# A change to a kernel

A Trainium2 kernel in raw Bass. Each change is traced through the code before it is run; then its result is given, and at the end why.

## The inputs

From the reference program:

~~~python
D_MODEL = 1024
BATCH = 1
SEQ = 256
DEPTH = 2
ATTN_HEADS = 8
ATTN_HEAD_DIM = 64
ATTN_V_DIM = 2 * ATTN_HEAD_DIM
ATTN_WIDTH = ATTN_HEADS * ATTN_V_DIM
Q_BLOCK = 128
NUM_BUCKETS = 32
MAX_DISTANCE = 128
SSM_INNER = 2 * D_MODEL
SSM_HEAD_DIM = 64
SSM_HEADS = SSM_INNER // SSM_HEAD_DIM
SSM_GROUPS = 4
SSM_STATE = 128
SSM_CONV = 5
SSM_CHUNK = 128
SSM_CONV_CH = SSM_INNER + 2 * SSM_GROUPS * SSM_STATE
MOE_GROUPS = 4
MOE_EXPERTS_PER_GROUP = 8
MOE_EXPERTS = MOE_GROUPS * MOE_EXPERTS_PER_GROUP
MOE_TOPK = 2
MOE_FF = 512
MOE_BLOCK = 128
Q_COLS = ATTN_HEADS * 2 * ATTN_HEAD_DIM
K_COLS = ATTN_HEADS * 2 * ATTN_HEAD_DIM
V_COLS = ATTN_WIDTH
Z_COLS = SSM_INNER
XBC_COLS = SSM_CONV_CH
DT_COLS = 2 * SSM_HEADS
GATE_COLS = D_MODEL
SPLITS = list(np.cumsum([Q_COLS, K_COLS, V_COLS, Z_COLS, XBC_COLS, DT_COLS, GATE_COLS]))
IN_COLS = Q_COLS + K_COLS + V_COLS + Z_COLS + XBC_COLS + DT_COLS + 2 * GATE_COLS
RMS_EPS = 1e-6
_drawn_inputs = setup_inputs
def setup_inputs(seed: int = 0) -> dict:
    key = jax.random.key(seed)
    ks = jax.random.split(key, 26)
    f32 = jnp.float32
    L = DEPTH
    def nrm(k, shape, scale):
        return jax.random.normal(k, shape, f32) * scale
    dt0 = jnp.exp(jax.random.uniform(ks[9], (L, 2, SSM_HEADS), f32, math.log(1e-3), math.log(1e-1)))
    return {
        "x": nrm(ks[0], (BATCH, SEQ, D_MODEL), 1.0),
        "norm1_g": 1.0 + nrm(ks[1], (L, D_MODEL), 0.02),
        "w_in": nrm(ks[2], (L, D_MODEL, IN_COLS), D_MODEL ** -0.5),
        "qk_norm_g": 1.0 + nrm(ks[3], (L, 2, ATTN_HEAD_DIM), 0.02),
        "lambda_qk": nrm(ks[4], (L, 4, ATTN_HEAD_DIM), 0.1),
        "attn_head_norm_g": 1.0 + nrm(ks[5], (L, ATTN_V_DIM), 0.02),
        "rel_bias": nrm(ks[6], (NUM_BUCKETS, ATTN_HEADS), 0.5),
        "conv_w": nrm(ks[7], (L, SSM_CONV, SSM_CONV_CH), SSM_CONV ** -0.5),
        "conv_b": nrm(ks[8], (L, SSM_CONV_CH), 0.02),
        "dt_bias": dt0 + jnp.log(-jnp.expm1(-dt0)),
        "a_log": jnp.log(jax.random.uniform(ks[10], (L, 2, SSM_HEADS), f32, 1.0, 16.0)),
        "d_skip": 1.0 + nrm(ks[11], (L, SSM_HEADS), 0.1),
        "ssm_norm_g": 1.0 + nrm(ks[12], (L, SSM_INNER), 0.02),
        "w_attn_out": nrm(ks[13], (L, ATTN_WIDTH, D_MODEL), ATTN_WIDTH ** -0.5),
        "w_ssm_out": nrm(ks[14], (L, SSM_INNER, D_MODEL), SSM_INNER ** -0.5),
        "w_out": nrm(ks[15], (L, D_MODEL, D_MODEL), D_MODEL ** -0.5),
        "norm2_g": 1.0 + nrm(ks[16], (L, D_MODEL), 0.02),
        "w_router_group": nrm(ks[17], (L, D_MODEL, MOE_GROUPS), D_MODEL ** -0.5),
        "b_router_group": nrm(ks[18], (L, MOE_GROUPS), 0.01),
        "w_router_expert": nrm(ks[19], (L, D_MODEL, MOE_EXPERTS), D_MODEL ** -0.5),
        "b_router_expert": nrm(ks[20], (L, MOE_EXPERTS), 0.01),
        "w_exp_gate": nrm(ks[21], (L, MOE_EXPERTS, D_MODEL, MOE_FF), D_MODEL ** -0.5),
        "w_exp_up": nrm(ks[22], (L, MOE_EXPERTS, D_MODEL, MOE_FF), D_MODEL ** -0.5),
        "w_exp_down": nrm(ks[23], (L, MOE_EXPERTS, MOE_FF, D_MODEL), MOE_FF ** -0.5),
    }
def setup_inputs(seed=0):
    import zlib
    import numpy as np
    out = dict(_drawn_inputs(seed))
    spreads = {}
    factors = {'b_router_group': 3.927}
    for name, (base, spread) in spreads.items():
        noise = np.random.default_rng([zlib.crc32(name.encode()), seed]).standard_normal(out[name].shape)
        drawn = base * np.exp(spread * noise) if base else spread * noise
        out[name] = jnp.asarray(drawn.astype(out[name].dtype))
    for name, factor in factors.items():
        out[name] = (out[name] * factor).astype(out[name].dtype)
    return out
~~~

## The kernel

This version passes the check below. Parts that the changes do not touch are left out, as marked.

~~~python
from contextlib import ExitStack
import numpy as np
import concourse.bass as bass
from concourse import mybir
F32 = mybir.dt.float32
F32R = mybir.dt.float32r
BF16 = mybir.dt.bfloat16
I32 = mybir.dt.int32
ALU = mybir.AluOpType
ACT = mybir.ActivationFunctionType
AX = mybir.AxisListType.X
P = 128
D = 1024
DEPTH = 2
TT = 2
KD = D // P
COLS = 512
HEADS, HD = 8, 64
SSM_HEADS, SSM_GROUPS, STATE = 32, 4, 128
# ... lines 20 to 22 left out
EXPERTS, GROUPS, PER_GROUP, FF = 32, 4, 8, 512
CAP = 64
PAIRS = PER_GROUP // 2
ALL_PAIRS = EXPERTS // 2
HALF = 4 * 64
QUARTERS = 4
HALVES = EXPERTS // 4
PASSES = TT * P // CAP
BUCKETS = 32
LOGITS = GROUPS + EXPERTS
# ... lines 33 to 35 left out
EPS = 1e-6
BIG = 1e30
SHARED = 5 * SSM_HEADS + GROUPS + EXPERTS + 4 * HD
# ... lines 39 to 44 stand in the diff
FB = XB + 6
CHUNKS = 8
HIGHS = 4
SLOT = KD * COLS
XBC0 = 3 * D + INNER
DT0 = XBC0 + INNER + 2 * SSM_GROUPS * STATE
GA0 = DT0 + 2 * SSM_HEADS
GM0 = GA0 + D
XT = INNER // P
BC = 2 * SSM_GROUPS
CT = XT + BC
ATT = HEADS * TT
UNITS_SCAN = TT * SSM_GROUPS
FEED = (("v1", FB, -1, 5), ("ga", FB + 1, 5, 10), ("gm", FB + 2, 10, ATT))
REST = (FB + 3) * CHUNKS
def feed(i):
    return [(name, b, k) for name, b, lo, hi in FEED for k in range(CHUNKS) if lo + k * (hi - lo) // CHUNKS == i]
# ... lines 62 to 70 left out
def bucket_onehot():
    width = 2 * TT * P
    oh = np.zeros((BUCKETS, width), np.float32)
# ... lines 74 to 83 stand in the diff
    f = [(("hT", k), 4 + k % 4) for k in range(KD)]
    for b in range(PB):
# ... lines 86 to 115 left out
        for name, _, k in feed(i):
# ... lines 117 to 163 left out
def chunk_use():
    table, used = [], 0
# ... lines 166 to 184 left out
    for key, bank in fills:
# ... lines 186 to 194 left out
    def __init__(self, layer, unit=None, group=None):
        self.layer, self.unit, self.group = layer, unit, group
# ... lines 197 to 199 left out
class Signal:
    def __init__(self, sem, mixer, unit, step=1, credit=0):
        self.sem, self.mixer, self.unit, self.step, self.credit = sem, mixer, unit, step, credit
    def at(self, ph, k):
        v = k * self.step + self.credit
        if ph.unit is not None:
            return self.sem, v + ph.unit * (self.unit * self.step)
        return self.sem, v + ph.layer * (self.mixer * self.step)
    def up(self, ph):
        ph.made[self] = ph.made.get(self, 0) + 1
        return self.sem, self.step
    def made(self, ph):
        return self.at(ph, ph.made[self])
def encoder(nc, x, columns, shared, w_router, w_dt, w_mix, rel_bias, w_exp_gate, w_exp_up, w_exp_down, out):
# ... lines 214 to 217 left out
    with ExitStack() as ctx:
        def sb(name, shape, dt=F32):
            return ctx.enter_context(nc.sbuf_tensor(name, shape, dt))
        def sig(name, mixer, unit, step=1, credit=0):
            return Signal(ctx.enter_context(nc.semaphore(name)), mixer, unit, step, credit)
# ... lines 223 to 230 left out
        def region(words):
            at = top[0]
            top[0] += words
            return at
        def view(at, *shape, dt=F32):
            n = int(np.prod(shape))
            views[0] += 1
            v = nc.alloc_sbuf_tensor_at(f"view{views[0]}", [P, n], dt, offset=at_bytes + 4 * at)[:, :]
            if len(shape) == 2:
                return v.rearrange("p (a b) -> p a b", b=shape[1])
            if len(shape) == 3:
                return v.rearrange("p (a b c) -> p a b c", b=shape[1], c=shape[2])
# ... lines 243 to 257 stand in the diff
        hTl = view(slot_at[3], KD, TT * P, dt=F32R)
        high = view(slot_at[3] + 2048, HIGHS, COLS, dt=F32R)
        Z = view(slot_at[4], TT, INNER)
        BCT = view(slot_at[5], BC, TT * P)
        Btok = view(slot_at[5] + 2048, TT, SSM_GROUPS * STATE)
        qkn = view(slot_at[5] + 3072, TT, COLS)
        ybuf = view(slot_at[5] + 3072, 2, COLS)
        hTh = view(r_h, KD, TT * P, dt=F32R)
        XN = view(r_xn, TT, D)
# ... lines 267 to 284 stand in the diff
        XNh = view(r_w, TT, D, dt=F32R)
        mgTh, mgTl = (view(r, KD, TT * P, dt=F32R) for r in (r_xn, r_w))
        sq = view(r_w, 2 * D)
        acc = view(r_w, 3, TT * P)
        us = view(r_w + 768, 3, TT * P)
        lg = view(r_w, 2, 2, TT * P)
# ... lines 291 to 297 stand in the diff
        M = view(r_m, GH, P)
        Lms = [view(r, 4 * P) for r in r_lm]
        dtwh, dtwl = (view(r, KD, 2 * SSM_HEADS, dt=F32R) for r in r_lm)
        r_dtw, r_dtm = region(KD * 2 * SSM_HEADS), region(5 * TT * 2 * SSM_HEADS)
# ... lines 302 to 304 left out
        S2 = [view(r, TT, HALF, dt=F32R) for r in (r_dtm, r_rt)]
        assert top[0] == WORDS
        stb = sb("stb", [P, COLS])
# ... lines 308 to 314 stand in the diff
        identb = sb("identb", [P, P], BF16)
        pick = sb("pick", [3 * SSM_HEADS, SSM_HEADS], BF16)
# ... lines 317 to 321 left out
        dec = sb("dec", [P, EXPERTS])
        maskh = sb("maskh", [P, TT, EXPERTS], BF16)
        onesb = sb("onesb", [P, P], BF16)
        lamc = sb("lamc", [P, 2, DEPTH])
        rel = sb("rel", [BUCKETS, HEADS])
# ... lines 327 to 342 left out
        parts = Mt[:, 256:448].bitcast(BF16).rearrange("p (c d s h) -> p c d s h", c=TT, d=2, s=3)
# ... lines 344 to 351 left out
        rk = sb("rk", [P, TT, EXPERTS])
        gw = sb("gw", [P, TT, EXPERTS])
        sb_logit = sb("logit", [P, TT, LOGITS + PADS])
        l40 = sb("in_group", [P, TT, EXPERTS + PADS])
        top8 = sb("top8", [P, 2, TT, 8])
        needles = sb("needles", [P, 2, TT, 8])
        found_g = view(r_rt, TT, GROUPS + PADS)
        found_e = view(r_rt + 64, TT, EXPERTS + PADS)
        flag = sb("flag", [P, 1], I32)
        gcol = sb("gcol", [P, 1])
# ... lines 362 to 372 stand in the diff
        def in_layers(name, *how, **more):
            return [sig(f"{name}_{i}", *how, **more) for i in range(DEPTH)]
        over_filled = list(zip(*(in_layers(f"over_filled{b}", 0, UNIT_FILLS[b], credit=1) for b in range(8))))
        over_drained = list(zip(*(in_layers(f"over_drained{b}", 0, UNIT_FILLS[b], credit=1) for b in range(8))))
        over_loaded = list(zip(*(in_layers(f"over_loaded{s}", 0, PAIRS, step=16) for s in range(6))))
# ... lines 378 to 380 left out
        over_yeh = in_layers("over_yeh", 0, 2 * PAIRS)
        high_ready = sig("high_ready", BLOCKS * CHUNKS, 0)
        low_ready = sig("low_ready", BLOCKS * CHUNKS, 0)
        chunk_used = sig("chunk_used", CHUNKS_COUNTED, 0)
        tile_high = sig("tile_high", 2 * KD + HEADS + XT, 0)
# ... lines 386 to 455 left out
        def drain(ph, *key):
            bank, _ = ph.plan(key)
            return drains(ph)[bank].up(ph)
        def out_of(ph, *key):
            bank, n = ph.plan(key)
            return drains(ph)[bank].at(ph, n)
# ... lines 462 to 470 stand in the diff
            eng.sem_inc(s_anchor, 1)
        def bank(ph, *key):
            return PS[:, ph.plan(key)[0], :]
        def weights(of, chunk):
            b, c = divmod(chunk, CHUNKS)
            if XB <= b < FB:
                return of[b % RING][:, 4 * (c % 2):4 * (c % 2) + 4, (c // 2) * P:(c // 2 + 1) * P]
            return of[b % RING][:, c, :]
# ... lines 479 to 484 left out
        def ds(i, n):
            return bass.ds(i, n) if not isinstance(i, int) else slice(i, i + n)
        def check_made(ph, signals):
            for name, s in signals.items():
                want = s.mixer if ph.unit is None else s.unit
                assert ph.made.get(s, 0) == want, (name, ph.made.get(s, 0), want)
        block = ctx.enter_context(nc.Block())
        @block.sync
        def _(sp):
# ... lines 494 to 500 left out
            def vectors(l, ph):
                def lr(a):
                    return a[ds(l, 1)]
                for dst, src in (
                    (bc[:, :], lr(shared).to_broadcast([P, SHARED])),
                    (wr[:, :, :].rearrange("p k c -> p (k c)"), lr(w_router).rearrange("a p c -> p (a c)")),
                ):
                    sp.dma_start(dst, src).then_inc(*small_in.up(ph))
            def step_weights(l, ph):
                def lr(a):
                    return a[ds(l, 1)]
                sp.dma_start(dtw[:, :, :].rearrange("p k c -> p (k c)"), lr(w_dt).rearrange("a p c -> p (a c)")
                             ).then_inc(*dtw_in.up(ph))
            def layer(l, last):
                ph = Phase(l)
# ... lines 516 to 544 stand in the diff
                for part in range(QUARTERS):
                    cols = slice(part * SLOT // QUARTERS, (part + 1) * SLOT // QUARTERS)
                    sp.dma_start(slot8[0].rearrange("p k c -> p (k c)")[:, cols], blocks[0][:, cols]
                                 ).then_inc(*first_loaded[part].up(ph))
                for i, src in enumerate(blocks):
                    if i == 0:
                        continue
                    if i < RING:
                        if l:
                            sp.wait_ge(*filled[4].at(ph, -1))
                    elif i - RING in (FB + 5, FB + 7):
                        sp.wait_ge(*chunk_used.at(ph, CHUNK_USE[(i - RING + 1) * CHUNKS - 1]))
                    else:
                        sp.wait_ge(*full(ph, *BLOCK_USE[i - RING]))
                    sp.dma_start(slot8[i % RING].rearrange("p k c -> p (k c)"), src).then_inc(*loaded[i % RING].up(ph))
# ... lines 560 to 562 left out
                    if l and i == RING - 1:
                        sp.wait_ge(*full(Phase(l - 1), "s", ALL_PAIRS - 1, 1, 1))
# ... lines 565 to 570 left out
                    if i == FB + 5:
                        sp.wait_ge(*out_of(ph, "sc", ATT - 1))
                        sp.wait_ge(*full(ph, "y", UNITS_SCAN - 1))
                        load(0, 0, 0)
                    if i == FB + 7:
                        sp.wait_ge(*full(ph, "gm", 1, 1))
# ... lines 577 to 587 left out
                load(0, 2, 1)
                load_guest(0)
                load(1, 0, 0)
                sp.wait_ge(*full(ph, "gT", KD - 1))
                load(1, 1, 1)
                sp.wait_ge(*full(ph, "wo", 0, 1))
                load(1, 0, 1)
                sp.wait_ge(*full(ph, "wo", 1, 1))
                load_guest(1)
                load(1, 1, 0)
                sp.wait_ge(*sumsq.at(ph, 19))
# ... lines 599 to 622 stand in the diff
                        if not last:
# ... lines 624 to 652 stand in the diff
                    sp.wait_ge(*before(ph, "g", j))
                    gate(ph, j, s)
# ... lines 655 to 660 left out
            def unit(ph):
                for j in range(PAIRS):
# ... lines 663 to 667 left out
            for n in range(2):
                for t in range(TT):
                    cols = slice(n * COLS, (n + 1) * COLS)
                    sp.wait_ge(*out_of(Phase(DEPTH - 1), "s", ALL_PAIRS - 1, t, n))
                    sp.dma_start(rows[:, t, cols], X[:, t, cols]).then_inc(s_out, 16)
            sp.wait_ge(s_out, 16 * 2 * TT)
        @block.tensor
        def _(pe):
# ... lines 676 to 720 left out
            def layer(l):
# ... lines 722 to 784 left out
                for c in range(CT + 3):
# ... lines 786 to 799 left out
                    if 0 <= e < XT + SSM_GROUPS:
                        src = us[:, e % 3, :] if e < XT else BCT[:, e - XT, :]
# ... lines 802 to 811 left out
                def decay_sums(i):
                    j, q = i // 2, i % 2
                    c, g = j // SSM_GROUPS, j % SSM_GROUPS
                    pe.wait_ge(*free(ph, "D", j, q))
# ... lines 816 to 827 left out
                    ins.then_inc(*fill(ph, "D", j, q))
# ... lines 829 to 849 left out
                for i in range(ATT + 2):
                    j, q = i // 2, i % 2
                    c, g = j // SSM_GROUPS, j % SSM_GROUPS
                    cs = slice(c * P, (c + 1) * P)
                    if i >= 2:
                        e = i - 2
                        h = e // 2
                        pe.wait_ge(*out_of(ph, "aT", e))
# ... lines 858 to 864 stand in the diff
                            decay_sums(i)
                            scores(i)
# ... lines 867 to 905 left out
                def both(name, n):
# ... lines 907 to 909 left out
                pe.wait_ge(*z_done.at(ph, UNITS_SCAN))
# ... lines 911 to 914 left out
                product(ph, both("ws", 0), FB + 5, 2, ymTh, ymTl, ahead=lambda k: pe.wait_ge(*out_of(ph, "mT", k)))
# ... lines 916 to 921 left out
                product(ph, both("wa", 0), FB + 9, 1, yaTh, yaTl, ahead=lambda k: pe.wait_ge(*out_of(ph, "yT", k)))
# ... lines 923 to 991 left out
            def put_back(ph, j, n):
# ... lines 993 to 995 left out
                for t in range(TT):
# ... lines 997 to 999 left out
                    pe.matmul(o, pick_t, yl, start=False, stop=True).then_inc(*fill(ph, "s", j, t, n))
            def first_pass(ph):
# ... lines 1002 to 1043 left out
                    ins.then_inc(*fill(ph, "G", j))
                for j in range(ALL_PAIRS):
# ... lines 1046 to 1059 stand in the diff
                                if j == 0 and kind == 0 and k == 5:
                                    pe.wait_ge(*sixth_loaded[e].at(ph, 1))
                                rows = (unused[e] if j == 0 and kind == 0 and k == 5
                                        else guests[e][:, k - KD + 2, :] if j == 0 and kind == 0 and k >= KD - 2
                                        else slot8[expert_block(j, kind, e)[1]][:, k, :])
                                ins = pe.matmul(bank(ph, name, j)[e * CAP:(e + 1) * CAP, :],
                                                xgT1[:, k, at + e * CAP:at + (e + 1) * CAP],
                                                rows, start=(k == 0), stop=(k == KD - 1))
                            if (j, kind, k) in ((0, 0, 0), (0, 0, 1), (0, 0, 3), (0, 0, 4), (0, 1, 3)):
                                ins.then_inc(*quarter_used.up(ph))
                        ins.then_inc(*fill(ph, name, j))
                        if kind == 0:
# ... lines 1072 to 1087 left out
                        gather(h + 1, 1)
                    pe.wait_ge(*out_of(ph, "hh", j))
                    def down(n, k):
                        for e in range(2):
                            ins = pe.matmul(PS[e * CAP:(e + 1) * CAP, 3 + n, :], hhT[:, k, e * CAP:(e + 1) * CAP],
                                            slot4[expert_block(j, 2, e)[1]][:, k, n * COLS:(n + 1) * COLS],
                                            start=(k == 0), stop=(k == FF // P - 1))
                        if k == FF // P - 1:
# ... lines 1096 to 1103 stand in the diff
                            for k in range(FF // P):
                                down(n, k)
                            if gathered(j):
                                gather(h + 1, 2 + n)
                    else:
                        for n in range(2):
# ... lines 1110 to 1116 stand in the diff
                                ins.then_inc(*quarter_used.up(ph))
                    if j == ALL_PAIRS // 2:
# ... lines 1119 to 1121 left out
                last = ALL_PAIRS - 1
# ... lines 1123 to 1137 left out
            def unit(ph):
# ... lines 1139 to 1149 left out
                for j in range(PAIRS):
                    for name, first in (("g", 4), ("u", 0)):
                        pe.wait_ge(*over_loaded[ph.layer][first].at(ph, j + 1))
                        pe.wait_ge(*over_loaded[ph.layer][first + 1].at(ph, j + 1))
# ... lines 1154 to 1194 left out
        def _(act):
# ... lines 1196 to 1199 left out
            def cast(ph, first, count):
                for chunk in range(first, first + count):
# ... lines 1202 to 1204 left out
                    elif b and c == 0:
                        act.wait_ge(*loaded[b % RING].at(ph, b // RING + (b % RING > 0)))
                    if chunk == REST + HIGHS:
                        act.wait_ge(*M_ready.at(ph, 2 * UNITS_SCAN))
                        act.wait_ge(*full(ph, "st", UNITS_SCAN - 1))
                    if chunk >= HIGHS:
                        act.wait_ge(*chunk_free(ph, chunk))
                    nc.scalar.activation(highs(chunk), weights(slot8, chunk), ACT.Copy).then_inc(*high_ready.up(ph))
# ... lines 1213 to 1216 left out
            def layer(l):
# ... lines 1218 to 1221 left out
                for i in range(2 * TT):
                    t, n = divmod(i, 2) if l == 0 else (i % 2, i // 2)
                    if l:
                        act.wait_ge(*out_of(Phase(l - 1), "s", ALL_PAIRS - 1, t, n))
# ... lines 1226 to 1239 left out
                def qk_out(b):
                    dst = qT if b < 2 else kT
# ... lines 1242 to 1247 left out
                for b in range(PB):
                    nxt = (b + 1) * CHUNKS
                    cast(ph, nxt, 2)
                    if b == 1:
                        act.wait_ge(*dtw_in.at(ph, 1))
                        nc.scalar.activation(dtwh.rearrange("p k h -> p (k h)"), dtw.rearrange("p k h -> p (k h)"),
                                             ACT.Copy).then_inc(*dtwh_ready.up(ph))
                    if b == 3:
                        act.wait_ge(*full(ph, "dtT"))
                        nc.scalar.activation(dts, bank(ph, "dtT")[0:2 * SSM_HEADS, 0:TT * P], ACT.Copy
                                             ).then_inc(*drain(ph, "dtT"))
                    for t in range(TT):
                        act.wait_ge(*full(ph, "p", b, t))
                        if b < 4:
                            if b:
                                act.wait_ge(*rs_in.at(ph, 1 + b))
# ... lines 1264 to 1270 stand in the diff
                                                 ACT.Silu).then_inc(*drain(ph, "p", b, t))
                        if b < PB - 1 or t == 0:
# ... lines 1273 to 1296 left out
                    if b == 7:
                        act.wait_ge(*full(ph, "cum"))
                        nc.scalar.activation(cumT.rearrange("p c d l -> p (c d l)"), PS[0:3 * SSM_HEADS, 6, :],
                                             ACT.Copy).then_inc(*drain(ph, "cum"))
                for c in range(CT + 3):
# ... lines 1302 to 1309 left out
                    if 0 <= e < CT:
# ... lines 1311 to 1313 left out
                        dst = us[:, e % 3, :] if e < XT else BCT[:, e - XT, :]
                        nc.scalar.activation(dst, acc[:, e % 3, :], ACT.Silu).then_inc(*u_ready.up(ph))
                    e = c - 3
                    if 0 <= e < XT + SSM_GROUPS:
                        dst = Xtok[:, :, e * P:(e + 1) * P] if e < XT else Btok[:, :, (e - XT) * P:(e - XT + 1) * P]
                        act.wait_ge(*full(ph, "xT", e))
                        nc.scalar.activation(dst, bank(ph, "xT", e)[:, 0:TT * P].rearrange("p (t c) -> p t c", t=TT),
                                             ACT.Copy).then_inc(*drain(ph, "xT", e))
                for i in range(ATT + 2):
# ... lines 1323 to 1330 left out
                    if i < ATT:
                        if i >= 2:
                            act.wait_ge(*M_ready.at(ph, i - 1))
                        act.wait_ge(*full(ph, "D", j, q))
# ... lines 1335 to 1343 left out
                        for c_ in range(TT if i == 0 else 0):
                            act.wait_ge(*full(ph, "cb", c_))
                            nc.scalar.activation(cbt[:, c_ * SSM_GROUPS:(c_ + 1) * SSM_GROUPS, :].rearrange("p g l -> p (g l)"),
                                                 bank(ph, "cb", c_), ACT.Copy).then_inc(*drain(ph, "cb", c_))
                    if 0 <= i - 1 < ATT:
# ... lines 1349 to 1352 left out
                        nc.scalar.activation(atT[:, e % 2, :], bank(ph, "aT", e)[:, 0:TT * P], ACT.Copy
# ... lines 1354 to 1360 left out
                        ins.then_inc(*p_ready.up(ph))
                    for name, b, k in (() if i else tuple(feed(-1))) + tuple(feed(i)):
# ... lines 1363 to 1369 stand in the diff
                    if i < ATT and q == 0:
                        act.wait_ge(*full(ph, "st", j))
                        if j:
                            act.wait_ge(*full(ph, "off", j - 1))
                        nc.scalar.activation(stb[:, :], bank(ph, "st", j), ACT.Copy).then_inc(*drain(ph, "st", j))
# ... lines 1375 to 1379 left out
                def sigmoid(name, to):
# ... lines 1381 to 1499 left out
            def rest(ph, j):
# ... lines 1501 to 1507 left out
                nc.scalar.activation(gcol[:, :], PS[:, 7, TT * P:TT * P + 1], ACT.Copy).then_inc(*drain(ph, "G", j))
# ... lines 1509 to 1523 left out
        def _(dve):
# ... lines 1525 to 1536 left out
            dve.wait_ge(s_const, 2 * DEPTH + 3)
# ... lines 1538 to 1549 left out
            def layer(l):
# ... lines 1551 to 1577 left out
                def rsqrt_by_column(count, width):
# ... lines 1579 to 1586 left out
                    for step in range(3):
                        to = r if step == 2 else y
# ... lines 1589 to 1679 left out
                for c in range(CT):
# ... lines 1681 to 1688 left out
                    for j in (0, 1, 3, 4):
                        o = j - 2
                        lo, hi = max(0, -o), TT * P - max(0, o)
# ... lines 1692 to 1696 left out
                for i in range(ATT + 2):
# ... lines 1698 to 1733 left out
                    if i < ATT:
                        Lm = Lms[i % 2]
                        dve.wait_ge(*L_ready.at(ph, i + 1))
                        v.tensor_tensor(Lm, PS[:, 5, :], Lm, ALU.add).then_inc(*drain(ph, "D", j, q))
# ... lines 1738 to 1751 left out
                        dve.wait_ge(*out_of(ph, "D", j, q))
# ... lines 1753 to 1767 left out
                def scan_gated(n):
                    for t in range(TT):
                        dve.wait_ge(*full(ph, "ws", n, t))
                        if n:
                            dve.wait_ge(*out_of(ph, "gm", 1, t))
# ... lines 1773 to 1781 left out
                for n in range(2):
                    for t in range(TT):
# ... lines 1784 to 1786 left out
                        if n:
                            dve.wait_ge(*out_of(ph, "ga", 1, t))
# ... lines 1789 to 1793 left out
                        v.tensor_tensor(m_, m_, sgm[n][:, t, :], ALU.add).then_inc(*mg_ready.up(ph))
# ... lines 1795 to 1817 left out
                gmax, v1, v2 = top8[:, 0, :, 0], top8[:, 1, :, 0], top8[:, 1, :, 1]
# ... lines 1819 to 1874 left out
                v.tensor_tensor(dd, v2, v1, ALU.subtract).then_inc(*soft.up(ph))
# ... lines 1876 to 1979 left out
        def _(pool):
# ... lines 1981 to 2081 left out
def blocked(w):
    n, rows, cols = w.shape
    b = w.reshape(n, rows // D, KD, P, cols // COLS, COLS).transpose(0, 4, 1, 3, 2, 5)
    return b.reshape(n, -1, P, KD * COLS)
def laid_out(inputs):
# ... lines 2087 to 2093 left out
    a["shared"] = np.concatenate([a[n].reshape(DEPTH, -1) for n in ("dt_bias", "a_log", "d_skip", "b_router_expert",
                                                                    "b_router_group", "lambda_qk")], axis=1)
    def rows_by_partition(w):
        return w.reshape(DEPTH, KD, P, -1).transpose(0, 2, 1, 3).reshape(DEPTH, P, -1)
# ... lines 2098 to 2100 left out
    main, ga, gm = (blocked(w) for w in (w_in[:, :, :DT0], w_in[:, :, GA0:GM0], w_in[:, :, GM0:]))
    wa, ws, wo = (blocked(a[n]) for n in ("w_attn_out", "w_ssm_out", "w_out"))
    parts = [main[:, 0:5], main[:, 6:10], main[:, 10:16], main[:, 5:6], ga[:, 0:1], gm[:, 0:1], ga[:, 1:], gm[:, 1:],
             ws, wa, wo]
# ... lines 2105 to 2112 stand in the diff
    import concourse.bacc as _bacc
    from concourse import mybir as _mybir
    from concourse.bass_utils import run_bass_kernel_spmd as _run
# ... lines 2116 to 2118 left out
    for name in _INS:
        a = _np.ascontiguousarray(inputs[name])
        arrays[f"in_{name}_dram"] = a
        args.append(nc.dram_tensor(f"in_{name}_dram", a.shape, _mybir.dt.from_np(a.dtype), kind="ExternalInput").ap())
    for i, (shape, dtype) in enumerate(_OUTS):
# ... lines 2124 to 2128 left out
~~~

## The check

Each version is built for the chip and then run in the instruction-level simulator with its race detector on. The run must end, and the outputs must be finite and agree with the reference within bounds. A version can fail by a data race, a semaphore race, a deadlock, NaN or inf, wrong values, a read of memory that it has not written, or a refusal by the build. The simulator fills memory that was never written with NaN and refuses most reads of bytes that still belong to an earlier tile.

## Change 1, to the kernel above

~~~diff
--- before.py
+++ after.py
@@ -39,6 +39,8 @@
 SLOTS = 10
 RING = 3
 ORDER = (7, 3, 6, 4, 5, 8, 1, 2, 0, 9)
+COUPLES = SLOTS // 2
+ALL_COUPLES = 3 * ALL_PAIRS
 BLOCKS = 28
 PB = 9
 XB = PB
@@ -74,10 +76,10 @@
     for j in range(width - 1):
         oh[int(bucket(np.array(TT * P - 1 - j))), j] = 1.0
     return oh
-def parts_of(n):
-    if n >= 6 * ALL_PAIRS - 6:
+def transfers_of(m):
+    if m >= ALL_COUPLES - 3:
         return 0
-    return {SLOTS: 5, SLOTS + 1: 5, SLOTS + 2: 2, SLOTS + 3: 2, SLOTS + 4: 2, SLOTS + 5: 2}.get(n, 1)
+    return 2 if m < COUPLES else {COUPLES: 5, COUPLES + 1: 2, COUPLES + 2: 2}.get(m, 1)
 def gathered(j):
     return j % 2 == 1 and j // 2 + 1 < HALVES
 def mixer_fills():
@@ -243,15 +245,20 @@
             if len(shape) == 4:
                 return v.rearrange("p (a b c d) -> p a b c d", b=shape[1], c=shape[2], d=shape[3])
             return v
-        slot_at = [region(SLOT) for _ in range(6)]
-        r_h, r_g, r_bt, r_m = region(2 * D), region(2 * D), region(HEADS * 384), region(1024)
-        slot_at += [r_h, r_bt]
+        r_bt, r_m = region(HEADS * 384), region(1024)
+        slot3 = region(SLOT)
+        r_h, r_g, slot4_ = region(2 * D), region(2 * D), region(SLOT)
+        slot5, r_q, r_k = region(SLOT), region(2 * D), region(2 * D)
+        slot1, slot2 = region(SLOT), region(SLOT)
+        r_v0, slot0, r_v1, r_x = region(D), region(SLOT), region(D), region(4 * D)
+        slot_at = [slot0, slot1, slot2, slot3, slot4_, slot5, r_h, r_bt, r_q, r_v1]
+        for first, second in zip(ORDER[::2], ORDER[1::2]):
+            assert slot_at[second] == slot_at[first] + SLOT
+        r_cbt, r_rt = region(UNITS_SCAN * P), region(8 * TT * EXPERTS)
+        r_lm = [region(4 * P) for _ in range(2)]
         X = view(region(2 * D), TT, D)
         r_xn = region(2 * D)
-        r_q, r_k, r_v, r_x = region(2 * D), region(2 * D), region(2 * D), region(4 * D)
-        r_cbt, r_rt = region(UNITS_SCAN * P), region(8 * TT * EXPERTS)
-        r_lm = [region(4 * P) for _ in range(2)]
-        slot_at += [r_q, r_v + D]
+        couples = [view(slot_at[first], 2, SLOT) for first in ORDER[::2]]
         slot8 = [view(a, KD, COLS) for a in slot_at]
         slot4 = [view(a, FF // P, D) for a in slot_at]
         low8 = [view(a, KD, COLS, dt=F32R) for a in slot_at[:RING]]
@@ -267,18 +274,18 @@
         YA = view(r_xn, TT, D)
         qT = view(r_q, HEADS, TT * P)
         kT = view(r_k, HEADS, TT * P)
-        V = view(r_v, TT, D)
+        V = [view(r, D) for r in (r_v0, r_v1)]
         yaTh, yaTl = (view(r, HEADS, TT * P, dt=F32R) for r in (r_q, r_k))
         S = view(r_q, TT, PER_GROUP * CAP, dt=F32R)
         XNl = view(r_xn, TT, D, dt=F32R)
         Sg = view(r_q + 1024, TT, PER_GROUP * CAP)
-        yeh, yel = (view(r_v + i * 2 * COLS, 2, COLS, dt=F32R) for i in range(2))
+        yeh, yel = (view(r, 2, COLS, dt=F32R) for r in (r_v0, r_v1))
         Xtok = view(r_x, TT, INNER)
         ymTh, ymTl = (view(r, XT, TT * P, dt=F32R) for r in (r_x, slot_at[5]))
         rowT = view(r_x + 3 * D, KD, TT * P)
         xgT = view(r_x, KD, PER_GROUP * CAP)
         xgT1 = view(r_x + 3 * D, KD, HALF)
-        yh, yl = (view(r_v + i * COLS, COLS, dt=F32R) for i in range(2))
+        yh, yl = (view(r_v0 + i * COLS, COLS, dt=F32R) for i in range(2))
         yh_end, yl_end = (view(r_x + 3 * D + i * COLS, COLS, dt=F32R) for i in range(2))
         BT = view(r_bt, HEADS, 384)
         r_w = region(2 * D)
@@ -291,7 +298,8 @@
         at_ = view(r_w + 1024, 2, TT * P)
         atT = view(r_w + 1536, 2, TT * P)
         ga0, gm0 = (view(r_g + i * 1024, TT, COLS) for i in range(2))
-        sga, sgm = ([view(r + n * 1024, TT, COLS) for n in range(2)] for r in (r_v, r_w))
+        sga = [view(r, TT, COLS) for r in (r_v0, r_v1)]
+        sgm = [view(r_w + n * 1024, TT, COLS) for n in range(2)]
         junk = view(r_q, 2 * D)
         cbt = view(r_cbt, UNITS_SCAN, P)
         high2 = view(r_cbt, HIGHS, COLS, dt=F32R)
@@ -308,7 +316,7 @@
         dts = stb[0:2 * SSM_HEADS, 0:TT * P]
         silug, hh = Lms
         unused = (stb[:, :], view(r_dtw, COLS))
-        guests = [view(r, 2, COLS) for r in (r_v, r_lm[0])]
+        guests = [view(r, 2, COLS) for r in (r_v0, r_lm[0])]
         hhT = stb.rearrange("p (k t) -> p k t", t=P)
         wr = sb("wr", [P, KD, GROUPS + EXPERTS])
         ident = sb("ident", [P, P])
@@ -362,11 +370,12 @@
         cmax = sb("cmax", [P, 1])
         filled = [sig(f"filled{b}", MIX_FILLS[b], 0, credit=1) for b in range(8)]
         drained = [sig(f"drained{b}", MIX_FILLS[b], 0, credit=1) for b in range(8)]
-        ring_loads = [len(range(s, BLOCKS, RING)) - (s == 0) if s < RING else 0 for s in range(SLOTS)]
+        ring_loads = [len(range(s, BLOCKS, RING)) - (s == 0) for s in range(RING)]
         first_loaded = [sig(f"first_loaded{i}", 1, 0, step=16) for i in range(QUARTERS)]
-        loaded = [sig(f"loaded{s}", ring_loads[s] + sum(parts_of(n) for n in range(ORDER.index(s), 6 * ALL_PAIRS, SLOTS)), 0,
-                      step=16) for s in range(SLOTS)]
-        tail_loaded = [[sig(f"tail_loaded{kind}_{i}", 2, 0, step=16) for i in range(QUARTERS)] for kind in (0, 1, 2)]
+        loaded = [sig(f"loaded{s}", ring_loads[s], 0, step=16) for s in range(RING)]
+        couple_loaded = [sig(f"couple_loaded{c}", sum(transfers_of(m) for m in range(c, ALL_COUPLES, COUPLES)), 0, step=16)
+                         for c in range(COUPLES)]
+        tail_loaded = [[sig(f"tail_loaded{kind}_{i}", 1, 0, step=16) for i in range(QUARTERS)] for kind in (0, 1, 2)]
         quarter_used = sig("quarter_used", 6, 0)
         guest_loaded = [sig(f"guest_loaded{e}", 1, 0, step=16) for e in range(2)]
         sixth_loaded = [sig(f"sixth_loaded{e}", 1, 0, step=16) for e in range(2)]
@@ -462,9 +471,10 @@
         def expert_block(j, kind, e):
             n = 6 * j + 2 * kind + e
             return n, ORDER[n % SLOTS]
-        def here(ph, j, kind, e):
-            n, slot = expert_block(j, kind, e)
-            return loaded[slot].at(ph, ring_loads[slot] + sum(parts_of(m) for m in range(n % SLOTS, n + 1, SLOTS)))
+        def here(ph, j, kind):
+            m = 3 * j + kind
+            c = m % COUPLES
+            return couple_loaded[c].at(ph, sum(transfers_of(i) for i in range(c, m + 1, COUPLES)))
         def all_passed(eng, of, ph):
             for b in range(8):
                 eng.wait_ge(*of[b].at(ph, of[b].mixer if ph.unit is None else of[b].unit))
@@ -516,29 +526,30 @@
                 def lr(a):
                     return a[ds(l, 1)]
                 blocks = [w_mix[ds(l * BLOCKS + b, 1)].rearrange("a p f -> p (a f)") for b in range(BLOCKS)]
+                def matrices(j, kind):
+                    w = (w_exp_gate, w_exp_up, w_exp_down)[kind][ds(l * ALL_PAIRS + j, 1)]
+                    return w.rearrange("a p (e f) -> p (a e) f", e=2)
                 def load(j, kind, e):
                     n, slot = expert_block(j, kind, e)
-                    src = (w_exp_gate, w_exp_up, w_exp_down)[kind][ds(l * EXPERTS + 2 * j + e, 1)]
-                    to = (slot4 if kind == 2 else slot8)[slot]
                     whole = SLOT - 3 * COLS if n < 2 else SLOT
-                    sp.dma_start(to.rearrange("p k f -> p (k f)")[:, 0:whole], src.rearrange("a p f -> p (a f)")[:, 0:whole]
-                                 ).then_inc(*loaded[slot].up(ph))
+                    sp.dma_start(couples[n // 2][:, e, 0:whole], matrices(j, kind)[:, e, 0:whole]
+                                 ).then_inc(*couple_loaded[n // 2].up(ph))
+                def load_couple(m):
+                    sp.dma_start(couples[m % COUPLES].rearrange("p e f -> p (e f)"),
+                                 matrices(m // 3, m % 3).rearrange("p e f -> p (e f)")
+                                 ).then_inc(*couple_loaded[m % COUPLES].up(ph))
                 def load_guest(e):
-                    src = w_exp_gate[ds(l * EXPERTS + e, 1)].rearrange("a p f -> p (a f)")[:, SLOT - 2 * COLS:]
-                    sp.dma_start(guests[e].rearrange("p k f -> p (k f)"), src).then_inc(*guest_loaded[e].up(ph))
+                    sp.dma_start(guests[e].rearrange("p k f -> p (k f)"), matrices(0, 0)[:, e, SLOT - 2 * COLS:]).then_inc(*guest_loaded[e].up(ph))
                 def load_sixth(e):
-                    src = w_exp_gate[ds(l * EXPERTS + e, 1)].rearrange("a p f -> p (a f)")[:, 5 * COLS:6 * COLS]
-                    sp.dma_start(unused[e], src).then_inc(*sixth_loaded[e].up(ph))
-                def load_part(n, part, parts, signal=None):
-                    load_rows(n, part * KD // parts, (part + 1) * KD // parts, signal)
-                def load_rows(n, lo, hi, signal=None):
-                    slot, cols = ORDER[n % SLOTS], slice(lo * COLS, hi * COLS)
-                    src = (w_exp_gate, w_exp_up, w_exp_down)[n % 6 // 2][ds(l * EXPERTS + 2 * (n // 6) + n % 2, 1)]
-                    to = (slot4 if n % 6 // 2 == 2 else slot8)[slot]
-                    sp.dma_start(to.rearrange("p k f -> p (k f)")[:, cols], src.rearrange("a p f -> p (a f)")[:, cols]
-                                 ).then_inc(*(signal or loaded[slot]).up(ph))
-                def used(n):
-                    j, kind = n // 6, n % 6 // 2
+                    sp.dma_start(unused[e], matrices(0, 0)[:, e, 5 * COLS:6 * COLS]).then_inc(*sixth_loaded[e].up(ph))
+                def load_part(m, part, parts, signal=None):
+                    load_rows(m, part * KD // parts, (part + 1) * KD // parts, signal)
+                def load_rows(m, lo, hi, signal=None):
+                    c, cols = m % COUPLES, slice(lo * COLS, hi * COLS)
+                    sp.dma_start(couples[c][:, :, cols], matrices(m // 3, m % 3)[:, :, cols]
+                                 ).then_inc(*(signal or couple_loaded[c]).up(ph))
+                def used(m):
+                    j, kind = m // 3, m % 3
                     return full(ph, *(("g", j), ("u", j), ("y2", j, 1))[kind])
                 if l:
                     sp.wait_ge(*filled[4].at(ph, -1))
@@ -599,24 +610,18 @@
                 for e in range(2):
                     load_sixth(e)
                 for i, (lo, hi) in enumerate(((5, 8), (0, 1), (1, 2), (2, 4), (4, 5))):
-                    if i:
-                        sp.wait_ge(*quarter_used.at(ph, i))
-                    for n in (SLOTS, SLOTS + 1):
-                        if i == 0:
-                            sp.wait_ge(*here(ph, 0, 0, n - SLOTS))
-                        load_rows(n, lo, hi)
+                    sp.wait_ge(*(quarter_used.at(ph, i) if i else here(ph, 0, 0)))
+                    load_rows(COUPLES, lo, hi)
                 for part in range(2):
                     sp.wait_ge(*(full(ph, "u", 0) if part else quarter_used.at(ph, 5)))
-                    for n in (SLOTS + 2, SLOTS + 3):
-                        load_part(n, part, 2)
+                    load_part(COUPLES + 1, part, 2)
                 for part in range(2):
                     sp.wait_ge(*(full(ph, "y2", 0, 1) if part else quarter_used.at(ph, 6)))
-                    for n in (SLOTS + 4, SLOTS + 5):
-                        load_part(n, part, 2)
-                for n in range(SLOTS + 6, 6 * ALL_PAIRS - 6):
-                    sp.wait_ge(*used(n - SLOTS))
-                    load(n // 6, n % 6 // 2, n % 2)
-                    if n == 2 * SLOTS:
+                    load_part(COUPLES + 2, part, 2)
+                for m in range(COUPLES + 3, ALL_COUPLES - 3):
+                    sp.wait_ge(*used(m - COUPLES))
+                    load_couple(m)
+                    if m == 2 * COUPLES:
                         sp.wait_ge(*flag_ready.at(ph, 1))
                         sp.sem_inc(s_anchor, 1)
                         over = sp.value_load(flag[0:1, 0:1], min_val=0, max_val=1)
@@ -624,29 +629,29 @@
                             channel_vectors(l + 1, Phase(l + 1))
                             vectors(l + 1, Phase(l + 1))
                 for kind in (0, 1, 2):
-                    first = 6 * (ALL_PAIRS - 1) + 2 * kind
-                    for n in (first, first + 1):
-                        sp.wait_ge(*used(n - SLOTS))
+                    m = ALL_COUPLES - 3 + kind
+                    sp.wait_ge(*used(m - COUPLES))
                     for part in range(QUARTERS):
-                        for n in (first, first + 1):
-                            load_part(n, part, QUARTERS, tail_loaded[kind][part])
-                check_made(ph, {f"loaded{s}": loaded[s] for s in range(SLOTS)})
+                        load_part(m, part, QUARTERS, tail_loaded[kind][part])
+                check_made(ph, {f"loaded{s}": loaded[s] for s in range(RING)}
+                           | {f"couple_loaded{c}": couple_loaded[c] for c in range(COUPLES)})
                 with sp.If(over > 0):
                     all_passed(sp, filled, ph)
                     with sp.Fori(1, PASSES) as b:
                         with sp.Fori(0, GROUPS) as g:
                             unit(Phase(l, (b - 1) * GROUPS + g, g))
                     all_passed(sp, over_drained[l], Phase(l, UNITS - 1))
-            def expert(ph, j, s):
-                return ds(ph.layer * EXPERTS + ph.group * PER_GROUP + (2 * j + s), 1)
+            def expert(w, ph, j, s):
+                both = w[ds(ph.layer * ALL_PAIRS + ph.group * PAIRS + j, 1)]
+                return both.rearrange("a p (e f) -> p (a e) f", e=2)[:, s, :]
             def gate(ph, j, s):
-                sp.dma_start(slot8[4 + s].rearrange("p k f -> p (k f)"), w_exp_gate[expert(ph, j, s)].rearrange("a p f -> p (a f)")
+                sp.dma_start(slot8[4 + s].rearrange("p k f -> p (k f)"), expert(w_exp_gate, ph, j, s)
                              ).then_inc(*over_loaded[ph.layer][4 + s].up(ph))
             def up(ph, j, s):
-                sp.dma_start(slot8[s].rearrange("p k f -> p (k f)"), w_exp_up[expert(ph, j, s)].rearrange("a p f -> p (a f)")
+                sp.dma_start(slot8[s].rearrange("p k f -> p (k f)"), expert(w_exp_up, ph, j, s)
                              ).then_inc(*over_loaded[ph.layer][s].up(ph))
             def down(ph, j, s):
-                sp.dma_start(slot4[2 + s].rearrange("p k f -> p (k f)"), w_exp_down[expert(ph, j, s)].rearrange("a p f -> p (a f)")
+                sp.dma_start(slot4[2 + s].rearrange("p k f -> p (k f)"), expert(w_exp_down, ph, j, s)
                              ).then_inc(*over_loaded[ph.layer][2 + s].up(ph))
             def pair(ph, j):
                 for s in range(2):
@@ -858,7 +863,7 @@
                         pe.wait_ge(*free(ph, "o", e))
                         for t in range(TT):
                             ins = pe.matmul(bank(ph, "o", e)[:, 0:P], atT[:, e % 2, t * P:(t + 1) * P],
-                                            V[:, t, h * P:(h + 1) * P], start=(t == 0), stop=(t == TT - 1))
+                                            V[t][:, h * P:(h + 1) * P], start=(t == 0), stop=(t == TT - 1))
                         ins.then_inc(*fill(ph, "o", e))
                     if i < ATT:
                         if i:
@@ -1046,14 +1051,13 @@
                     h, at = j // 2, (j % 2) * 2 * CAP
                     for kind, name in enumerate(("g", "u")):
                         if j < ALL_PAIRS - 1:
-                            pe.wait_ge(*here(ph, j, kind, 0))
-                            pe.wait_ge(*here(ph, j, kind, 1))
+                            pe.wait_ge(*here(ph, j, kind))
                         pe.wait_ge(*free(ph, name, j))
                         for k in range(KD):
                             if kind == 0 and j % 2 == 0 and k % 2 == 0:
                                 pe.wait_ge(*out_of(ph, "xg", h, k // 2))
                             if j == ALL_PAIRS - 1 and k % 2 == 0:
-                                pe.wait_ge(*tail_loaded[kind][k // 2].at(ph, 2))
+                                pe.wait_ge(*tail_loaded[kind][k // 2].at(ph, 1))
                             for e in range(2):
                                 if j == 0 and kind == 0 and k == KD - 2:
                                     pe.wait_ge(*guest_loaded[e].at(ph, 1))
@@ -1096,8 +1100,7 @@
                             ins.then_inc(*fill(ph, "y2", j, n))
                         return ins
                     if j < ALL_PAIRS - 1:
-                        for e in range(2):
-                            pe.wait_ge(*here(ph, j, 2, e))
+                        pe.wait_ge(*here(ph, j, 2))
                     if 0 < j < ALL_PAIRS - 1:
                         for n in range(2):
                             pe.wait_ge(*free(ph, "y2", j, n))
@@ -1110,7 +1113,7 @@
                             pe.wait_ge(*free(ph, "y2", j, n))
                         for k in range(FF // P):
                             if j:
-                                pe.wait_ge(*tail_loaded[2][k].at(ph, 2))
+                                pe.wait_ge(*tail_loaded[2][k].at(ph, 1))
                             for n in range(2):
                                 ins = down(n, k)
                             if j == 0 and k == 1:
@@ -1264,7 +1267,7 @@
                             nc.scalar.activation(sq[:, t * COLS:(t + 1) * COLS], bank(ph, "p", b, t), ACT.Square
                                                  ).then_inc(*sumsq.up(ph))
                         elif b == 4:
-                            nc.scalar.activation(V[:, t, 0:COLS], bank(ph, "p", b, t), ACT.Copy
+                            nc.scalar.activation(V[t][:, 0:COLS], bank(ph, "p", b, t), ACT.Copy
                                                  ).then_inc(*drain(ph, "p", b, t))
                         else:
                             nc.scalar.activation(Z[:, t, (b - 5) * COLS:(b - 4) * COLS], bank(ph, "p", b, t),
@@ -1363,7 +1366,7 @@
                         cast(ph, b * CHUNKS + k + HIGHS, 1)
                         if k == CHUNKS - 1:
                             for t in range(TT):
-                                dst = {"v1": V[:, t, COLS:], "ga": ga0[:, t, :], "gm": gm0[:, t, :]}[name]
+                                dst = {"v1": V[t][:, COLS:], "ga": ga0[:, t, :], "gm": gm0[:, t, :]}[name]
                                 act.wait_ge(*full(ph, name, 0, t))
                                 nc.scalar.activation(dst, bank(ph, name, 0, t), ACT.Copy
                                                      ).then_inc(*drain(ph, name, 0, t))
@@ -2105,8 +2108,8 @@
     a["w_mix"] = np.concatenate(parts, axis=1).reshape(DEPTH * BLOCKS, P, SLOT)
     for name in ("w_exp_gate", "w_exp_up", "w_exp_down"):
         w = a[name]
-        w = w.reshape(DEPTH * EXPERTS, w.shape[2] // P, P, w.shape[3]).transpose(0, 2, 1, 3)
-        a[name] = w.reshape(DEPTH * EXPERTS, P, SLOT)
+        w = w.reshape(DEPTH * ALL_PAIRS, 2, w.shape[2] // P, P, w.shape[3]).transpose(0, 3, 1, 2, 4)
+        a[name] = w.reshape(DEPTH * ALL_PAIRS, P, 2 * SLOT)
     return a
 def kernel(**inputs):
     import numpy as _np
~~~

### Trace

1. Hunks in order.
   - Constants: `COUPLES` = 5, `ALL_COUPLES` = 48.
   - `transfers_of(m)` replaces `parts_of(n)`.
   - Region block: reorders the SBUF regions, splits `r_v` into `r_v0` and `r_v1`, adds `couples`.
   - Views: `V` becomes a list; `yeh`/`yel`, `yh`/`yl`, `sga` and `guests[0]` are rebased.
   - Signals: `loaded` kept for 3 ring slots, `couple_loaded` added for 5 couples, `tail_loaded` total 2 to 1.
   - `here` loses its `e` argument.
   - SP: `matrices`, `load`, `load_couple`, `load_rows`, `used`, refill loops, tail, `check_made`, overflow `expert`.
   - PE: V operand, `here` and tail waits.
   - ACT: two V writes.
   - Host: pair-major expert weights.

2. Are the couples adjacent? `SLOT` is 8·512 = 4096 words. `ORDER` pairs as (7,3), (6,4), (5,8), (1,2), (0,9).
   - `r_bt` 3072 + `r_m` 1024 = 4096, then `slot3`.
   - `r_h` 2048 + `r_g` 2048, then `slot4_`.
   - `slot5`, then `r_q`. `slot1`, then `slot2`. `slot0`, then `r_v1`.
   The new assert holds for all five. Slot 8 is `r_q`+`r_k`, 4096 words. Slot 9 is `r_v1` (1024) plus the first 3072 words of `r_x`, just as `r_v + D` was. No region's total size changes (`r_v0`+`r_v1` = 2048), so `top[0] == WORDS` still holds.

3. Does any view run out of its region into a neighbour that has moved?
   - `rowT` and `xgT1` start at `r_x + 3 * D` with 2048 words: 1024 in `r_x` and 1024 beyond. The next region is `r_cbt`, 8·128 = 1024, as before.
   - `high2` at `r_cbt` takes 2048: `r_cbt` 1024 + `r_rt` 512 + `r_lm[0]` 512. These three are still allocated in that order.
   - `guests[1]` at `r_lm[0]` takes 1024, both `r_lm` regions, still adjacent.
   - `high` at `slot_at[3] + 2048` ends at 4096. `Btok`, `qkn` and `ybuf` end at 4096 in slot 5. `ymTh` fills `r_x`, `ymTl` slot 5.
   - `S`, `Sg`, `junk` stay in 2048 words of `r_q`; `XN`, `mgTh`, `XNl` in `r_xn`.
   Every printed spill meets the same neighbour. A few view lines are left out.

4. Do the rebased views overlap anything new? `V[t]` is 1024 words in `r_v0` or `r_v1`. `sga[n]`, `yeh` and `yel` are 1024 each, exactly the halves. `yh`, `yl` are 512 + 512 in `r_v0`; `guests[0]` is 1024 in `r_v0`. Previously the first half of `r_v` lay outside every slot and the second began slot 9. `r_v0` again lies outside every slot, and `r_v1` begins slot 9. Each alias therefore competes with the same load as before.

5. V operands. ACT writes `V[t][:, 0:COLS]` at b = 4 and `V[t][:, COLS:]` for `v1`, both [128,512] against a PSUM bank of that shape. PE reads `V[t][:, h * P:(h + 1) * P]`, [128,128] at base partition 0. Together the two writes cover all 1024 columns, and the waits around them are unchanged.

6. Data layout. `reshape(DEPTH * ALL_PAIRS, 2, rows // P, P, cols).transpose(0, 3, 1, 2, 4)` gives [pair, p, e, k, col], then [32, 128, 8192]. Gate: 8·512 = 4096 per expert; down: 4·1024 = 4096. `matrices(j, kind)` selects row `l*16 + j` and yields [128, 2, 4096]; the merged axis `a` has size 1. Slot n = 6j + 2·kind + e holds expert 2j+e: `couples[n // 2][:, e]` for n < 10 is slot `ORDER[n]`. For later m, `couples[m % 5][:, e]` is `ORDER[(2m+e) % 10]`, which `expert_block` computes. Overflow: `layer*16 + group*4 + j`, half s, is expert group·8 + 2j + s. Its six slot destinations are unchanged in shape.

7. DMA shapes. `load`: [128,2560] for couple 0, otherwise [128,4096]. `load_couple`: [128,8192], 32 KiB contiguous per partition. `load_rows`: [128,2,n] on both sides. Dim 0 alone carries the partitions and `e` is a step inside the row, inside one 8192-word tensor. The Trainium skill requires exactly that of an SBUF DMA pattern. The few runs per row stay far below its descriptor limit.

8. Counts per layer. Couple 0: m = 0 gives 2, m = 5 gives 5, m = 10 to 40 give 7, m = 45 gives 0; total 14. Issued: two `load`, five `load_rows(COUPLES, ...)`, seven `load_couple`: 14. Couples 1 and 2: 2+2+7 = 11, matching two loads, two parts, seven couples. Couple 3: 2 plus m = 8 to 43, eight, is 10. Couple 4: 2 plus m = 9 to 44, eight, is 10. The `load` calls left out must supply the rest of the ten initial transfers; they are unchanged and keep the signature. `check_made` agrees. The ring totals are 10−1, 9, 9, and no expert transfer increments `loaded` any more. ACT's wait `b // RING + (b % RING > 0)` therefore has the right layer offset.

9. Can a wait on a shared couple semaphore be met by the wrong DMAs? The Trainium skill warns that two DMAs in flight on one semaphore can mix their engine increments. Couple 0, first trip: PE and SP both wait `here(ph, 0, 0)` = 32, the full sum of both transfers. Nothing else on that semaphore is issued before SP has passed this wait, so 32 means both landed. The five transfers of m = 5 may overlap, but PE next waits `here(1, 2)` = 7·16 = 112, again the full sum. m = 10 is issued only after `used(5)` = full y2 of j = 1, which PE reaches past 112.
   Middle trip, m = 23 (c = 3): PE waits 2+4 = 6 transfers, 96, and m = 28 follows `used(23)`. Last, m = 44: 10·16 = 160. In layer 1 each value rises by the layer total, and those loads follow the earlier users. No intermediate sum is waited on.

10. Couples 1 and 2 on their second fill: part 0 of m = 6 follows `quarter_used` 5, the u matmul at (0,1,3), which PE issues after `here(0, 1)` = 32. Part 0 of m = 7 follows `quarter_used` 6 at k = 1 of j = 0, after `here(0, 2)`. Both are ordered after the initial transfers landed. Part 0 covers k 0 to 3 of u, or k 0 to 1 of down, the rows already read. Part 1 follows full u or y2 of j = 0. No overwrite of unread rows.

11. Does the joined (5,8) refill overwrite something early? It writes rows 5 to 7 of slots 7 and 3, which the first fill skipped; PE reads those k from `unused` and `guests`. The former code waited for each expert separately before the same write; the new one waits for both first, so it is only later. PE's k = 0 work at j = 0 does not need m = 5, so no cycle arises.

12. Tail: m = 45, 46, 47 wait `used(40)`, `used(41)`, `used(42)`, the last users of couples 0, 1, 2. Each quarter is one DMA of [128,2,1024] covering both experts. PE waits `.at(ph, 1)` = 16 before k = 0, 2, 4, 6, or each down k. One total per layer, so layer 1 waits 32. The quarter is two rows of 512, or one of 1024: it matches.

13. Refill loop: m = 8 waits `used(3)` = full g of j = 1, m = 9 full u of j = 1. The flag read moves from after n = 20 to after n = 21; n = 21 waited on the same event, so no new dependency appears. The next ring load into slots 0 to 2 still waits `filled[4].at(ph, -1)`, which follows PE's couple waits, so the semaphore split loses no write ordering.

14. Weighing: no printed address, count or order breaks. The riskiest access is the joint couple transfer on a shared semaphore, closed by `here` waiting the full `sum(transfers_of(i) ...)` and by refills behind `used(m - COUPLES)`. The spill of `xgT1` into `r_cbt` is closed by the kept region order. What remains is an unseen use of `r_v` or of the old `here`. The forecast is a pass.

Verdict before the run: it passes the check (chance of passing: 90 in 100).

### Result

The version read memory that it had not written, or went out of bounds.

~~~text
RuntimeError: Attempt to read data for sbuf tensor view14_62 (id: 20) accessed memory that's potentially conflicting with
  - view2_50 (line 240, 
~~~

## Trying a fix

The message, cut after "line 240,", refuses a read through view14_62 of bytes that belong to view2_50. Views number in call order: `X` is 1, the five `couples` are 2 to 6, `slot8` is 7 to 16. So view2 is `couples[0]`, and view14 is `slot8[7]`, both at `slot_at[7]`. The new `load`, `load_couple` and `load_rows` write expert weights through `couples`; the matmul rows still read `slot8[...]`, and `down` reads `slot4[...]`. Equal addresses do not make these the same tensor. The old loads wrote through the very view that PE read. A repair must give writer and reader one tensor; changing both PE reads keeps the joint transfers. Overflow loads still write `slot8` and `slot4`, which their left-out reads likely use.

~~~diff
--- before.py
+++ after.py
@@ -1066,5 +1066,5 @@
                                 rows = (unused[e] if j == 0 and kind == 0 and k == 5
                                         else guests[e][:, k - KD + 2, :] if j == 0 and kind == 0 and k >= KD - 2
-                                        else slot8[expert_block(j, kind, e)[1]][:, k, :])
+                                        else couples[(3 * j + kind) % COUPLES][:, e, k * COLS:(k + 1) * COLS])
                                 ins = pe.matmul(bank(ph, name, j)[e * CAP:(e + 1) * CAP, :],
                                                 xgT1[:, k, at + e * CAP:at + (e + 1) * CAP],
@@ -1095,5 +1095,5 @@
                         for e in range(2):
                             ins = pe.matmul(PS[e * CAP:(e + 1) * CAP, 3 + n, :], hhT[:, k, e * CAP:(e + 1) * CAP],
-                                            slot4[expert_block(j, 2, e)[1]][:, k, n * COLS:(n + 1) * COLS],
+                                            couples[(3 * j + 2) % COUPLES][:, e, k * D + n * COLS:k * D + (n + 1) * COLS],
                                             start=(k == 0), stop=(k == FF // P - 1))
                         if k == FF // P - 1:
~~~

Both PE reads now name the tensor that the joint DMAs write. The gate and up row k is at `k * COLS`, the down row at `k * D + n * COLS`, so addresses, shapes and waits stay as they were, and no view is added. The risks are a left-out reader that still uses `slot8` or `slot4` for these weights, or a later fault such as a race that this refusal hid. The counts traced above make that unlikely. Chance of passing: 85 in 100.

The patched version passed the check.

The run confirms that the refusal is gone once PE reads through `couples`; the patched version was not run on a chip. The patch only quiets the check: the matmuls fetch the same bytes behind the same waits. It gives up no overlap and no part of the change. Slices of `couples` put in place of `slot8` and `slot4` might be another place to mend. What the tries say of the overflow reads is a guess at left-out lines.

## Why change 1 failed

The rule comes from the check's own text: most reads of bytes that still belong to an earlier tile are refused. The run shows that this holds even when they are the intended bytes. Before the change, `to = (slot4 if kind == 2 else slot8)[slot]` gave the loads the reader's handle, and that protected these reads.

On a chip the harm is to the checker only: the Trainium skill describes an operand as a start address with steps and counts, without a tensor name, and `here` already orders the read after both transfers.

The trace in hindsight. Step 6 is where the fault was passed over: "`couples[m % 5][:, e]` is `ORDER[(2m+e) % 10]`, which `expert_block` computes" proves equal addresses and treats that as the same tensor. Step 7 then checks the shapes, partition pattern and run counts of the new DMAs but not which tensor they write, and step 14 concludes "no printed address, count or order breaks". Its next claim, "What remains is an unseen use of `r_v` or of the old `here`", is false: the refused read through `slot8` is printed, and so is the read through `slot4`.

No step asked under which handle PE reads what SP now writes. Step 5 had that comparison at hand for `V`, where writer and reader both use `V[t]`. The unchanged reads stood in the kernel listing, and each `view` call makes its own tensor through `alloc_sbuf_tensor_at`.

Step 3 also has a slip without effect: it says that `Btok` ends at 4096 in slot 5, but 2048 plus its 1024 words is 3072, still inside the slot. The patched version leaves the regions, semaphore totals and waits as they were, and it passes.

To carry over. When a change makes a writer or a reader go through a separately allocated view over the same SBUF bytes, check that every read goes through the tensor by which those bytes were last written, or a slice or rearrangement of it. Equal addresses do not satisfy this checker.
